# A change to a kernel

A Trainium2 kernel in raw Bass for eight cores. Each change is traced through the code before it is run; then its result is given, and at the end why.

## The reference

~~~python
import math
import jax, jax.numpy as jnp
from jax import lax
import numpy as np
D_MODEL = 1024
BATCH = 8
SEQ = 2048
DEPTH = 2
F32 = jnp.float32
EPS = 1e-6
N_SUB = 3
D_FF = ((8 * D_MODEL // 3 + 127) // 128) * 128
FFN_RES_WEIGHT = 0.5
D_MIX = D_MODEL
POOL_WINDOWS = (2, 4, 8, 16)
N_POOL = len(POOL_WINDOWS)
POOL_WIDTH = D_MIX // 2
POOL_GD = POOL_WIDTH // N_POOL
SGU_WIDTH = D_MIX // 2
SGU_HEADS = 4
SGU_HD = SGU_WIDTH // SGU_HEADS
CHUNK = 128
SSM_WIDTH = D_MIX
SSM_GROUP = 16
SSM_GROUPS = SSM_WIDTH // SSM_GROUP
SSM_STATE = 64
DT_MIN = 1e-3
DT_MAX = 1e-1
N_EVEN = (DEPTH + 1) // 2
N_ODD = DEPTH // 2
kernel_name = 'hybrid_pool_sgu_s5_macaron_adaln'
def rmsnorm(x, g):
    xf = x.astype(F32)
    y = xf * lax.rsqrt(jnp.mean(xf * xf, axis=-1, keepdims=True) + EPS)
    return (y * g.astype(F32)).astype(x.dtype)
def sublayer(x, fn, mod_k, g_pre, g_post, res_weight):
    shift, scale, gate = mod_k[:, 0, None, :], mod_k[:, 1, None, :], mod_k[:, 2, None, :]
    h = rmsnorm(x, g_pre) * (1.0 + scale) + shift
    y = rmsnorm(fn(h), g_post)
    return x + res_weight * gate * y
def swiglu(h, w_in, w_out):
    a, b = jnp.split(h @ w_in, 2, axis=-1)
    return (jax.nn.silu(a) * b) @ w_out
def pool_mixer(a, w_group, ch_scale):
    s_len = a.shape[1]
    cs = jnp.cumsum(a.astype(F32), axis=1)
    pos = jnp.arange(1, s_len + 1, dtype=F32)[None, :, None]
    diffs = []
    for g, w in enumerate(POOL_WINDOWS):
        sl = slice(g * POOL_GD, (g + 1) * POOL_GD)
        c_g = cs[..., sl]
        lagged = jnp.pad(c_g, ((0, 0), (w, 0), (0, 0)))[:, :s_len]
        mean = (c_g - lagged) / jnp.minimum(pos, float(w))
        diffs.append(mean - a[..., sl].astype(F32))
    d = jnp.stack(diffs, axis=2).astype(a.dtype)
    y = jnp.einsum('bsgi,gio->bsgo', d, w_group)
    return y.reshape(a.shape) * ch_scale
def sgu_mixer(z, ln_g, ln_b, w_s, b_s):
    u, v = jnp.split(z, 2, axis=-1)
    bsz, s_len, _ = u.shape
    vf = v.astype(F32).reshape(bsz, s_len, SGU_HEADS, SGU_HD)
    mu = jnp.mean(vf, axis=-1, keepdims=True)
    var = jnp.mean(jnp.square(vf - mu), axis=-1, keepdims=True)
    vn = ((vf - mu) * lax.rsqrt(var + EPS)).reshape(bsz, s_len, SGU_WIDTH) * ln_g + ln_b
    vn = vn.astype(u.dtype).reshape(bsz, s_len // CHUNK, CHUNK, SGU_HEADS, SGU_HD)
    causal = jnp.tril(jnp.ones((CHUNK, CHUNK), dtype=bool))
    w = jnp.where(causal[None], w_s, 0.0)
    s = jnp.einsum('hts,bcshd->bcthd', w, vn) + b_s.T[None, None, :, :, None]
    return u * s.reshape(bsz, s_len, SGU_WIDTH)
def s5_mixer(u, lam_re, lam_im, b_re, b_im, c_re, c_im, d_skip, log_dt, w_glu):
    bsz, s_len, _ = u.shape
    lam = lax.complex(lam_re.astype(F32), lam_im.astype(F32))
    dt = jnp.exp(log_dt.astype(F32))[:, None]
    lam_bar = jnp.exp(lam * dt)
    bmat = lax.complex(b_re.astype(F32), b_im.astype(F32))
    b_bar = ((lam_bar - 1.0) / lam)[..., None] * bmat
    cmat = lax.complex(c_re.astype(F32), c_im.astype(F32))
    uf = u.astype(F32)
    ug = uf.reshape(bsz, s_len, SSM_GROUPS, SSM_GROUP).astype(jnp.complex64)
    bu = jnp.einsum('gpn,bsgn->bsgp', b_bar, ug)
    a_seq = jnp.broadcast_to(lam_bar, (1, s_len) + lam_bar.shape)
    def combine(left, right):
        a_l, x_l = left
        a_r, x_r = right
        return a_r * a_l, a_r * x_l + x_r
    _, states = lax.associative_scan(combine, (a_seq, bu), axis=1)
    y = jnp.einsum('gnp,bsgp->bsgn', cmat, states).real.reshape(bsz, s_len, SSM_WIDTH)
    y = y + d_skip.astype(F32) * uf
    g = jax.nn.gelu(y).astype(u.dtype)
    a, b = jnp.split(g @ w_glu, 2, axis=-1)
    return a * jax.nn.sigmoid(b)
def setup_inputs(seed: int = 0) -> dict:
    key = jax.random.key(seed)
    ks = iter(jax.random.split(key, 32))
    def nrm(shape, scale):
        return jax.random.normal(next(ks), shape, F32) * scale
    D = D_MODEL
    x = nrm((BATCH, SEQ, D), 1.0)
    c = nrm((BATCH, D), 1.0)
    ada_w = nrm((DEPTH, D, N_SUB * 3 * D), 0.5 * D ** -0.5)
    ada_b = nrm((DEPTH, N_SUB * 3 * D), 0.02)
    norm_pre = 1.0 + nrm((DEPTH, N_SUB, D), 0.02)
    norm_post = 1.0 + nrm((DEPTH, N_SUB, D), 0.02)
    ffn_w_in = nrm((DEPTH, 2, D, 2 * D_FF), D ** -0.5)
    ffn_w_out = nrm((DEPTH, 2, D_FF, D), D_FF ** -0.5)
    ab_w_in = nrm((N_EVEN, D, POOL_WIDTH + 2 * SGU_WIDTH), D ** -0.5)
    pool_w = nrm((N_EVEN, N_POOL, POOL_GD, POOL_GD), POOL_GD ** -0.5)
    pool_scale = 1.0 + nrm((N_EVEN, POOL_WIDTH), 0.1)
    sgu_ln_g = 1.0 + nrm((N_EVEN, SGU_WIDTH), 0.02)
    sgu_ln_b = nrm((N_EVEN, SGU_WIDTH), 0.02)
    sgu_w = nrm((N_EVEN, SGU_HEADS, CHUNK, CHUNK), 0.5 * CHUNK ** -0.5)
    sgu_b = 1.0 + nrm((N_EVEN, SGU_HEADS, CHUNK), 0.02)
    ab_w_out = nrm((N_EVEN, POOL_WIDTH + SGU_WIDTH, D), (POOL_WIDTH + SGU_WIDTH) ** -0.5)
    ssm_w_in = nrm((N_ODD, D, SSM_WIDTH), D ** -0.5)
    n_idx = jnp.arange(SSM_STATE, dtype=F32)
    ssm_lam_re = -0.5 + nrm((N_ODD, SSM_GROUPS, SSM_STATE), 0.01)
    ssm_lam_im = jnp.pi * n_idx + nrm((N_ODD, SSM_GROUPS, SSM_STATE), 0.01)
    ssm_b_re = nrm((N_ODD, SSM_GROUPS, SSM_STATE, SSM_GROUP), (2 * SSM_GROUP) ** -0.5)
    ssm_b_im = nrm((N_ODD, SSM_GROUPS, SSM_STATE, SSM_GROUP), (2 * SSM_GROUP) ** -0.5)
    ssm_c_re = nrm((N_ODD, SSM_GROUPS, SSM_GROUP, SSM_STATE), SSM_STATE ** -0.5)
    ssm_c_im = nrm((N_ODD, SSM_GROUPS, SSM_GROUP, SSM_STATE), SSM_STATE ** -0.5)
    ssm_d = nrm((N_ODD, SSM_WIDTH), 1.0)
    ssm_log_dt = jax.random.uniform(next(ks), (N_ODD, SSM_GROUPS), F32,
                                    math.log(DT_MIN), math.log(DT_MAX))
    ssm_w_glu = nrm((N_ODD, SSM_WIDTH, 2 * D), SSM_WIDTH ** -0.5)
    return {'x': x, 'c': c, 'ada_w': ada_w, 'ada_b': ada_b,
            'norm_pre': norm_pre, 'norm_post': norm_post,
            'ffn_w_in': ffn_w_in, 'ffn_w_out': ffn_w_out,
            'ab_w_in': ab_w_in, 'pool_w': pool_w, 'pool_scale': pool_scale,
            'sgu_ln_g': sgu_ln_g, 'sgu_ln_b': sgu_ln_b, 'sgu_w': sgu_w, 'sgu_b': sgu_b,
            'ab_w_out': ab_w_out, 'ssm_w_in': ssm_w_in,
            'ssm_lam_re': ssm_lam_re, 'ssm_lam_im': ssm_lam_im,
            'ssm_b_re': ssm_b_re, 'ssm_b_im': ssm_b_im,
            'ssm_c_re': ssm_c_re, 'ssm_c_im': ssm_c_im,
            'ssm_d': ssm_d, 'ssm_log_dt': ssm_log_dt, 'ssm_w_glu': ssm_w_glu}
def reference(x, c, ada_w, ada_b, norm_pre, norm_post, ffn_w_in, ffn_w_out,
              ab_w_in, pool_w, pool_scale, sgu_ln_g, sgu_ln_b, sgu_w, sgu_b, ab_w_out,
              ssm_w_in, ssm_lam_re, ssm_lam_im, ssm_b_re, ssm_b_im, ssm_c_re, ssm_c_im,
              ssm_d, ssm_log_dt, ssm_w_glu):
    cond = jax.nn.silu(c)
    for l in range(DEPTH):
        mod = (cond @ ada_w[l] + ada_b[l]).reshape(-1, N_SUB, 3, D_MODEL)
        i = l // 2
        x = sublayer(x, lambda h: swiglu(h, ffn_w_in[l, 0], ffn_w_out[l, 0]),
                     mod[:, 0], norm_pre[l, 0], norm_post[l, 0], FFN_RES_WEIGHT)
        if l % 2 == 0:
            def mix(h):
                z = h @ ab_w_in[i]
                y_a = pool_mixer(z[..., :POOL_WIDTH], pool_w[i], pool_scale[i])
                y_b = sgu_mixer(jax.nn.gelu(z[..., POOL_WIDTH:]), sgu_ln_g[i], sgu_ln_b[i],
                                sgu_w[i], sgu_b[i])
                return jnp.concatenate([y_a, y_b], axis=-1) @ ab_w_out[i]
        else:
            def mix(h):
                return s5_mixer(h @ ssm_w_in[i], ssm_lam_re[i], ssm_lam_im[i],
                                ssm_b_re[i], ssm_b_im[i], ssm_c_re[i], ssm_c_im[i],
                                ssm_d[i], ssm_log_dt[i], ssm_w_glu[i])
        x = sublayer(x, mix, mod[:, 1], norm_pre[l, 1], norm_post[l, 1], 1.0)
        x = sublayer(x, lambda h: swiglu(h, ffn_w_in[l, 1], ffn_w_out[l, 1]),
                     mod[:, 2], norm_pre[l, 2], norm_post[l, 2], FFN_RES_WEIGHT)
    return x
~~~

## The kernel

This version passes the check below. Parts that the changes do not touch are left out, as marked.

~~~python
import contextlib
import numpy as np
import concourse.bass as bass
import concourse.mybir as mybir
from concourse.bass_utils import run_bass_kernel_spmd
F32 = mybir.dt.float32
BF16 = mybir.dt.bfloat16
AF = mybir.ActivationFunctionType
ALU = mybir.AluOpType
D = 1024
S = 2048
HS = 1024
DFF = 2816
NM = 22
EPS = 1e-6
ENGS = ("pe", "act", "dve", "pool", "sp")
ORDER = [(0, 0, 0.5), (0, 1, 1.0), (0, 2, 0.5), (1, 0, 0.5), (1, 1, 1.0), (1, 2, 0.5)]
GRAN = 256
SLACK = 700.0
TABLE_SET = {AF.Silu: "silu", AF.Sin: "silu", AF.Ln: "nle", AF.Exp: "nle", AF.Gelu_apprx_tanh: "gelu", AF.Sigmoid: "sig"}
# ... lines 21 to 43 left out
class View:
    def __init__(self, ap, key, n, space, f32, far=False):
        self.ap, self.key, self.n, self.space, self.f32, self.far = ap, key, n, space, f32, far
class Prog:
    def __init__(self, nc):
        self.nc = nc
        self.ops = []
# ... lines 51 to 56 left out
        for name, lo, hi in keys:
            out.extend((name, g) for g in range(lo // GRAN, (hi + GRAN - 1) // GRAN))
        return out
    def op(self, eng, fn, reads=(), writes=(), chan=None, cost=100.0, cls=1, fset=None, nbytes=0, batch=None, tgt=0.0, after=(), slack=SLACK):
# ... lines 61 to 106 left out
        ops = self.ops
# ... lines 108 to 170 left out
    def emit(self, final_wait_eng="sp"):
        nc = self.nc
        ops = [self.ops[i] for i in self.seq]
# ... lines 174 to 211 left out
        with contextlib.ExitStack() as st:
            esem = {e: st.enter_context(nc.semaphore("s_" + e)) for e in ENGS}
            csem = {c: st.enter_context(nc.semaphore("c_%d" % i)) for i, c in enumerate(total)}
            block = st.enter_context(nc.Block())
            def make(e):
                def body(eng):
                    for o in ops:
                        if o["eng"] != e:
                            continue
                        for key, val in waits[o["i"]]:
                            if key[0] == "chan":
                                eng.wait_ge(csem[key[1]], val)
                            else:
                                eng.wait_ge(esem[key[1]], self.ops[val]["cnt"])
# ... lines 226 to 239 left out
class Sb:
# ... lines 241 to 243 left out
    def view(self, off, dims, f32, p0, np_):
        sz = 4 if f32 else 2
        if off % sz:
            raise ValueError("alignment")
        w = self.nbytes // sz
        e = off // sz
        lo = e + sum(min(0, s * (c - 1)) for s, c in dims)
        hi = e + sum(max(0, s * (c - 1)) for s, c in dims) + 1
        if lo < 0 or hi > w:
            raise ValueError("%s: %d to %d of %d" % (self.name, lo, hi, w))
        ap = bass.AP(self.h[f32], p0 * w + e, [[w, np_]] + [list(d) for d in dims])
# ... lines 255 to 261 stand in the diff
        return self.view(off, dims, False, p0, np_)
def build():
    nc = bass.Bass("TRN2", target_bir_lowering=False)
    def din(name, shape):
        return nc.dram_tensor(name, list(shape), F32, kind="ExternalInput").ap()
    d_x = din("xT", [D, S])
    d_c = din("cB", [128, 1024])
    d_ada = din("ada_r", [2, 72, 128, 1024])
    d_adab = din("adab_r", [128, 2, 72])
    d_npre = din("npre_r", [128, 2, 3, 8])
    d_npost = din("npost_r", [128, 2, 3, 8])
    d_win = din("win_r", [2, 2, NM, 128, 2048])
    d_wout = din("wout_r", [2, 2, 8, 128, NM * 128])
    d_abp = din("abp_r", [2, 128, 2048])
    d_abu = din("abu_r", [2, 128, 2048])
    d_abv = din("abv_r", [2, 128, 2048])
    d_about = din("about_r", [4, 128, 2048])
    d_poolw = din("poolw_r", [128, 512])
# ... lines 280 to 297 left out
    Ud = [nc.dram_tensor("Ud_scr%d" % p, [8192, 128], BF16, kind="Internal").ap() for p in range(2)]
    Yd = [nc.dram_tensor("Yd_scr%d" % p, [8192, 128], BF16, kind="Internal").ap() for p in range(2)]
# ... lines 300 to 303 left out
    Xs = [nc.dram_tensor("Xs_scr%d" % p, [1024, 1024], F32, kind="Internal").ap() for p in range(2)]
    Ad = nc.dram_tensor("Ad_scr", [128, 672], F32, kind="Internal").ap()
    d_out = nc.dram_tensor("outT", [D, S], F32, kind="ExternalOutput").ap()
    st = contextlib.ExitStack()
    with st:
        def sb(name, nbytes):
            return Sb(st.enter_context(nc.sbuf_tensor(name, [128, nbytes // 4], F32)), name, nbytes)
        NRING = 5
        X = sb("xT_sb", 65536)
        U = sb("Ureg", 45056)
        Y = sb("Yreg", 32768)
        H = [sb("HA", 16384), sb("HB", 16384)]
        RING = sb("ring", NRING * 4096)
        SQ = sb("sqt", 2048)
        RS = sb("rstd", 8192)
        COND = sb("cond", 2048)
        CST = sb("consts", 3840)
        ps_t = st.enter_context(nc.psum_tensor("ps", [128, 4096], F32))
        ps_h = {True: ps_t, False: ps_t.bitcast(BF16)}
        def PS(bank, col=0, dims=((1, 512),), f32=True, p0=0, np_=128):
            w = 4096 if f32 else 8192
            per = w // 8
            ap = bass.AP(ps_h[f32], p0 * w + bank * per + col, [[w, np_]] + [list(d) for d in dims])
            n = 1
            for _, c in dims:
                n *= c
            hi = col + sum(s * (c - 1) for s, c in dims)
            return View(ap, ("ps", bank * GRAN, (bank + hi // per + 1) * GRAN), n, "ps", f32)
        P = Prog(nc)
        def keys(*views):
            return [v.key for v in views if isinstance(v, View)]
# ... lines 335 to 339 left out
        def mm(o, l, r, start=True, stop=True, cls=0, after=(), slack=SLACK):
            P.op("pe", lambda e: e.matmul(o.ap, l.ap, r.ap, start=start, stop=stop), reads=keys(l, r), writes=keys(o),
                 cost=max(0.8 * l.n, r.n / 2.4 + 2.2) * (4 if r.f32 else 1), cls=cls, after=after, slack=slack)
        def tr(o, i, ident, cls=-1):
            P.op("pe", lambda e: e.transpose(o.ap, i.ap, ident.ap), reads=keys(i, ident), writes=keys(o), cost=120.0, cls=cls, slack=2500.0)
        def act(o, i, func, bias=0.0, scale=1.0, cls=1, after=()):
            r, w = rw([o], [i, bias, scale])
            c = 186.0 + 0.833 * i.n + (93.0 if isinstance(bias, View) else 0) + (93.0 if isinstance(scale, View) else 0)
            if i.far or o.far:
                c += 0.85 * i.n
            P.op("act", lambda e: e.activation(out=o.ap, in_=i.ap, func=func, bias=raw(bias), scale=raw(scale)),
                 reads=r, writes=w, cost=c, cls=cls, fset=TABLE_SET.get(func), after=after)
        def tt(o, a, b, op, cls=1):
            r, w = rw([o], [a, b])
            P.op("dve", lambda e: e.tensor_tensor(out=o.ap, in0=a.ap, in1=b.ap, op=op), reads=r, writes=w,
                 cost=(a.n * (1.75 if o.far else 1.0) + 151) / 0.96, cls=cls)
        def stt(o, a, s, b, op0, op1, cls=1):
            r, w = rw([o], [a, s, b])
            P.op("dve", lambda e: e.scalar_tensor_tensor(out=o.ap, in0=a.ap, scalar=raw(s), in1=b.ap, op0=op0, op1=op1),
                 reads=r, writes=w, cost=(a.n + 200) / 0.96, cls=cls)
        def ts(o, a, s1, s2, op0, op1=None, cls=1):
            r, w = rw([o], [a, s1, s2])
            if op1 is None:
                fn = lambda e: e.tensor_scalar(out=o.ap, in0=a.ap, scalar1=raw(s1), scalar2=None, op0=op0)
            else:
                fn = lambda e: e.tensor_scalar(out=o.ap, in0=a.ap, scalar1=raw(s1), scalar2=raw(s2), op0=op0, op1=op1)
            P.op("dve", fn, reads=r, writes=w, cost=(a.n / 2 + 151) / 0.96, cls=cls)
# ... lines 367 to 369 left out
        def cp(o, a, cls=1):
            r, w = rw([o], [a])
            P.op("dve", lambda e: e.tensor_copy(out=o.ap, in_=a.ap), reads=r, writes=w, cost=(a.n / 2 + 151) / 0.96, cls=cls)
        def ms(o, val, cls=1):
            P.op("dve", lambda e: e.memset(o.ap, val), writes=keys(o), cost=(o.n + 100) / 0.96, cls=cls)
        def dma(q, o, i, chan, batch, nbytes, reads=(), writes=(), cls=1, tgt=0.0, after=()):
            P.op(q, lambda e: e.dma_start(out=raw(o), in_=raw(i)), reads=list(reads) + keys(i), writes=list(writes) + keys(o),
                 chan=chan, batch=batch, cost=530.0 if q == "pool" else 400.0, nbytes=nbytes, cls=cls, tgt=tgt, after=after)
# ... lines 378 to 388 left out
        o_inv, o_psc, o_lng, o_lnb = const(64), const(16), const(16), const(16)
        o_bn, o_mv, o_ln = const(192), const(256), const(128)
        o_carry = const(256)
        ones = CST.b(o_ones, [[1, 128]])
# ... lines 393 to 396 left out
        def modc(s, i, n=1):
            v = CST.f(o_mod + (s * 24 + i) * 4, [[1, n]])
            return own(v, "mod0", i, n) if s == 0 else v
        def gsc(s, k, n=1):
            v = CST.f(o_gs + (s * 8 + k) * 4, [[1, n]])
            return own(v, "gs0", k, n) if s == 0 else v
        coefc = lambda s, k, n=1: CST.f(o_coef + (s * 8 + k) * 4, [[1, n]])
        x_at = lambda k, t, n=512: X.f((t // HS) * 32768 + k * 4096 + (t % HS) * 4, [[1, n]])
        h_at = lambda p, k, t, n=512: H[p].b(k * 2048 + t * 2, [[1, n]])
        y_at = lambda k, nn, n=512, yb=None: (yb or Y).f(k * 4096 + nn * 2048, [[1, n]])
# ... lines 407 to 409 left out
        def bat():
            batch_n[0] += 1
            return batch_n[0]
        def ring_load(src, n, f32=False, after=()):
            if f32:
                s = NRING - 1
            else:
                s = ring_n[0] % (NRING - 1)
                ring_n[0] += 1
            v = (RING.f if f32 else RING.b)(s * 4096, [[1, n]])
            dma("sp" if f32 else "pool", v, src, ("ring", s, f32), bat(), 128 * n * 4, after=after)
            return s
        rb = lambda s, off, n=128: RING.b(s * 4096 + off * 2, [[1, n]])
# ... lines 423 to 426 left out
        def load_x(n, after=()):
# ... lines 428 to 432 left out
        def mod_tile(s, mt, slot_view):
            l, sub, _ = ORDER[s]
            o = modc(s, mt)
            P.op("dve", lambda e: e.scalar_tensor_tensor(out=slot_view.ap, in0=slot_view.ap, scalar=1.0, in1=COND.b(0, [[1, 1024]]).ap,
                                                         op0=ALU.mult, op1=ALU.mult, accum_out=o.ap),
                 reads=keys(slot_view, COND.b(0, [[1, 1024]])), writes=keys(slot_view, o), cost=1400.0, cls=0)
# ... lines 439 to 448 left out
        bs = bat()
        for o_, src, n in ((o_adab, d_adab, 144), (o_npre, d_npre, 48), (o_npost, d_npost, 48), (o_inv, d_invfix, 16),
                           (o_psc, d_pscale, 4), (o_lng, d_lng, 4), (o_lnb, d_lnb, 4)):
            dims = [[72, 2], [1, 72]] if n == 144 else ([[24, 2], [8, 3], [1, 8]] if n == 48 else [[1, n]])
# ... lines 453 to 474 left out
        def mod_feed(rate):
            mod_acc[0] += rate
            while mod_queue and (mod_acc[0] >= 1.0 or mod_queue[0][1] in ("a", "b")):
                s_, mt = mod_queue.pop(0)
                if mt == "a":
                    mod_fin(s_, 0)
                elif mt == "b":
                    mod_fin(s_, 1)
                else:
                    l, sub, _ = ORDER[s_]
                    slot = ring_load(d_ada[l, sub * 24 + mt], 1024, f32=True)
                    mod_tile(s_, mt, RING.f(slot * 4096, [[1, 1024]]))
                    mod_acc[0] -= 1.0
        def mod_need(s_, part):
            while (s_, part) in mod_queue:
                mod_acc[0] = max(mod_acc[0], 0.0)
# ... lines 491 to 497 stand in the diff
            sq_n[0] += 1
            return SQ.b((sq_n[0] % 2) * 1024, [[1, n]])
        def stat(chain, i, bank, acc, q, slack=SLACK, after=()):
            if not chain or i >= 6:
                if chain and i == 6:
                    plus(q, acc, q)
# ... lines 504 to 509 stand in the diff
                pre_stats(s, p, nn)
            for nn in range(2):
                pre_rstd(nn)
            for nn in range(2):
                pre_h(s, p, nn, yb)
        def pre_stats(s, p, nn, slot=None, after=()):
            chain = (s, p) in PRE_CHAIN
# ... lines 517 to 523 stand in the diff
            act(r, PS(6 + nn), AF.Ln, bias=EPS)
            act(r, r, AF.Exp, scale=-0.5, cls=-2)
# ... lines 526 to 533 stand in the diff
            for t, n, bk in blocks:
                r2[t] = RS.f(t * 4, [[1, n]])
                act(r2[t], PS(4 + bk, 0, [[1, n]]), AF.Ln, bias=EPS)
                act(r2[t], r2[t], AF.Exp, scale=-0.5, cls=-2)
# ... lines 538 to 558 stand in the diff
            l, sub, _ = ORDER[s]
            f = 0 if sub == 0 else 1
            if s == 0 and p == 0 and lo == 0:
                slots = [ring_load(d_win[l, f, m], 2048, after=[ada_dma[(9, 12, 14, 15)[m]]]) for m in range(4)]
                for i in range(8):
                    nn, m = i // 4, i % 4
                    pa = (i % 2) * 2
                    if i == 3:
                        pre_stats(0, 0, 1, slot=lambda k: U.b(36864 + k * 1024, [[1, 512]]), after=[last[0], mark[1] - 1])
                        pre_rstd(1)
                        pre_h(0, 0, 1)
                    for which, bank in ((0, pa), (1, pa + 1)):
                        for k in range(8):
                            mm(PS(bank), rb(slots[m], k * 256 + which * 128), h_at(p, k, nn * 512), start=(k == 0), stop=(k == 7))
                    last[0] = len(P.ops) - 1
                    act(u_at(m, nn), PS(pa), AF.Silu, cls=0)
                    tt(u_at(m, nn), PS(pa + 1), u_at(m, nn), ALU.mult, cls=0)
                    mark.append(len(P.ops) - 1)
                    if nn:
                        mod_feed(feed)
                return
            for m in range(lo, hi):
                slot = ring_load(d_win[l, f, m], 2048)
                for nn in range(2):
                    pa, pb = nn * 2, nn * 2 + 1
                    for which, bank in ((0, pa), (1, pb)):
                        for k in range(8):
                            mm(PS(bank), rb(slot, k * 256 + which * 128), h_at(p, k, nn * 512), start=(k == 0), stop=(k == 7))
# ... lines 587 to 593 stand in the diff
                base = (j % 2) * 2
                for half in range(2):
                    slot = ring_load(d_wout[l, f, j, :, half * 1408:(half + 1) * 1408], 1408)
                    for nn in range(2):
# ... lines 598 to 611 stand in the diff
            for t, n, bk in ((0, 512, 0), (512, 256, 1), (768, 256, 2)):
                bk = 4 + bk
                for j in range(8):
# ... lines 615 to 621 stand in the diff
                    acc = RS.f(t * 4, [[1, n]])
                    q = stat_to((s, p) in POST_CHAIN, j, acc, n)
                    tt(q, PS(bank, 0, [[1, n]]), y, ALU.mult, cls=0)
                    if t == 0 and j < 6:
                        load_last(10 + j, [len(P.ops) - 1])
                    stat((s, p) in POST_CHAIN, j, PS(bk, 0, [[1, n]]), acc, q, slack=SLACK + 1.0)
                post_norm(s, p, store=True, blocks=((t, n, bk - 4),))
        PI = float(np.pi)
        def s5_setup():
            b1 = bat()
            so = {}
            off = [0]
            def alloc(nm, nbytes):
                so[nm] = off[0]
# ... lines 636 to 651 left out
            HB = H[1]
# ... lines 653 to 729 left out
            for pb in range(8):
                ptab = lambda d, im, n: Y.f(so["pw"] + (im * 9 + d) * 128 + pb * 16, [[1, 4], [32, n], [0, 16]])
                prev = lambda im: Y.f(so["pwr"] + im * 1024 + pb * 16, [[1, 4], [32, 8], [0, 16]])
                src = lambda o, n: Y.f(o + pb * 256, [[16, 4], [0, n], [1, 16]])
# ... lines 734 to 749 left out
                for pp in range(4):
                    for g2 in range(2):
                        p0 = g2 * 64
                        pair = pb * 4 + pp
                        o = PS(4 + g2, pp * 128, [[1, 128]], p0=0, np_=32)
                        lr = Y.f(o_b + pair * 64, [[1, 32]], p0, 64)
                        li = Y.f(o_b + 4096 + pair * 64, [[1, 32]], p0, 64)
                        mm(o, lr, Y.f(so["cpr"] + pp * 576, [[1, 128]], p0, 64), start=True, stop=False, cls=-1)
                        mm(o, li, Y.f(so["cpi"] + pp * 576, [[1, 128]], p0, 64), start=False, stop=True, cls=-1)
                for g2 in range(2):
                    ko = o_k + 224 + g2 * 480
                    act(HB.b(ko, [[480, 4], [1, 128]], 0, 16), PS(4 + g2, 0, [[128, 4], [1, 128]], np_=16), AF.Copy, cls=2)
                    tt(HB.b(ko, [[480, 4], [1, 16]], 0, 16), PS(4 + g2, 0, [[128, 4], [1, 16]], np_=16),
                       Y.f(o_dd + pb * 512 + g2 * 64, [[32, 4], [1, 16]], 0, 16), ALU.add, cls=2)
                dma("sp", Kd[:, pb * 1920:(pb + 1) * 1920], HB.b(o_k, [[1, 1920]], 0, 16), "s5k", bat(), 61440, writes=[("Kd", pb * 8 * GRAN, (pb + 1) * 8 * GRAN)])
            kv = Kd.rearrange("n (g e) -> n g e", e=240)
            tv = Td.rearrange("p (g c) -> p g c", c=128)
            bt = bat()
# ... lines 768 to 878 stand in the diff
            R, base, slots = (Y, 0, 8) if p == 0 else (U, 32768, 5)
            uv = Ud[p].rearrange("(m j q) c -> m q j c", j=8, q=128)
            for mt in range(8):
                if mt % 2 == 0:
                    slot = ring_load(d_ssmin[mt // 2], 2048)
                us = base + (mt % slots) * 2048
                for nn in range(2):
                    bank = (mt % 2) * 2 + nn
                    for k in range(8):
                        mm(PS(bank), rb(slot, k * 256 + (mt % 2) * 128), h_at(p, k, nn * 512), start=(k == 0), stop=(k == 7))
                    act(R.b(us + nn * 128, [[128, 8], [1, 64]]), PS(bank, 0, [[1, 8], [8, 64]]), AF.Copy, cls=0)
                dma("sp", uv[mt], R.b(us, [[128, 8], [1, 128]]), ("ud", mt), bat(), 262144,
                    writes=[("Ud%d" % p, mt * GRAN, (mt + 1) * GRAN)])
        spill_b = [None]
        def spill(p, ks=range(8), after=()):
            if ks[0] == 0:
                spill_b[0] = bat()
            b = spill_b[0]
            for k in ks:
                dma("sp", Xs[p][k * 128:(k + 1) * 128, :], X.f(p * 32768 + k * 4096, [[1, 1024]]), "spill", b, 524288, after=after,
                    writes=[("Xs", (p * 8 + k) * GRAN, (p * 8 + k + 1) * GRAN)])
        def reload(p, ks=range(8), after=()):
            for k in ks:
                dma("sp", X.f(p * 32768 + k * 4096, [[1, 1024]]), Xs[p][k * 128:(k + 1) * 128, :], ("rel", k), bat(), 524288, after=after,
                    reads=[("Xs", (p * 8 + k) * GRAN, (p * 8 + k + 1) * GRAN)])
        def s5(p):
# ... lines 905 to 915 left out
            def sphase(blk):
                xo = (blk % 2) * 8192
                for pp in range(8):
                    bank = 4 + (pp // 2) % 2
# ... lines 920 to 961 left out
            def yphase(blk):
# ... lines 963 to 977 left out
                dma("sp", yv[:, blk * 2:(blk + 1) * 2, :], X.b(ys, [[1024, 2], [1, 1024]]), ("yd", blk % 2), bat(), 524288,
                    writes=[("Yd%d" % p, blk * 2 * GRAN, (blk * 2 + 2) * GRAN)])
# ... lines 980 to 987 left out
        def load_g(p):
            gv = Yd[p].rearrange("(m j q) c -> m q j c", j=8, q=128)
            for k in range(8):
                dma("sp", H[0].b(k * 2048, [[128, 8], [1, 128]]), gv[k], ("g", k), bat(), 262144,
                    reads=[("Yd%d" % p, k * GRAN, (k + 1) * GRAN)])
        def glu(yb, each=None, chain=False):
            for j2 in range(8):
                slot = ring_load(d_glu[j2], 2048)
                for nn in range(2):
# ... lines 997 to 1002 left out
                    tt(y, PS(pa), y, ALU.mult, cls=0)
                    acc = RS.f(nn * 2048, [[1, 512]])
                    q = stat_to(chain, j2, acc)
                    act(q, y, AF.Square, cls=0)
                    if each is not None and nn == 1:
                        each(j2, [len(P.ops) - 1])
                    stat(chain, j2, PS(4 + nn), acc, q)
        pre_stats(0, 0, 0)
        pre_rstd(0)
        pre_h(0, 0, 0)
        win(0, 0, 0.5, 0, 4)
        s5_setup()
        load_x(2, [mark[2]])
        load_x(3, [mark[4]])
# ... lines 1017 to 1044 stand in the diff
        pre_norm(3, 0)
        wout(2, 1, 0.6)
        win(3, 0, 1.0)
        post_norm(2, 1)
        pre_norm(3, 1)
        wout(3, 0, 0.6)
        post_norm(3, 0)
        pre_norm(4, 0)
        for m in range(9):
            win(3, 1, 0.0, m, m + 1)
            if m < 8:
                spill(0, [m], [len(P.ops) - 1])
            mod_feed(1.0)
        ssm_in(0)
        s5(0)
        win(3, 1, 1.0, 9, NM)
        wout(3, 1, 0.0)
        post_norm(3, 1)
        pre_norm(4, 1)
        load_g(0)
        glu(U, lambda j, a: reload(0, [j], a))
        ssm_in(1)
        post_norm(4, 0, perm=True, yb=U)
        spill(0)
        pre_norm(5, 0)
# ... lines 1070 to 1076 stand in the diff
        post_norm(5, 0, store=True)
        for m in range(NM):
            win(5, 1, 0.0, m, m + 1)
            if m % 2 == 0 and m >= 2:
                load_last((m - 2) // 2, [len(P.ops) - 1])
        wout_last(5, 1)
        P.finish_batches()
        P.schedule()
        P.emit()
# ... lines 1086 to 1148 left out
~~~

## The check

Each version is built for the chip and then run in the instruction-level simulator with its race detector on. The run must end, and the outputs must be finite and agree with the reference within bounds. A version can fail by a data race, a semaphore race, a deadlock, NaN or inf, wrong values, a read of memory that it has not written, or a refusal by the build. The simulator fills memory that was never written with NaN and refuses most reads of bytes that still belong to an earlier tile.

## Change 1, to the kernel above

~~~diff
--- before.py
+++ after.py
@@ -255,7 +255,8 @@
         n = 1
         for _, c in dims:
             n *= c
-        return View(ap, (self.name, lo * sz, hi * sz), n, "sb", f32, abs(dims[-1][0]) * sz >= 32)
+        fine = 16 if self.name == "consts" else 1
+        return View(ap, (self.name, lo * sz * fine, hi * sz * fine), n, "sb", f32, abs(dims[-1][0]) * sz >= 32)
     def f(self, off, dims, p0=0, np_=128):
         return self.view(off, dims, True, p0, np_)
     def b(self, off, dims, p0=0, np_=128):
@@ -491,7 +492,7 @@
                 mod_feed(1.0)
         sq_n = [0]
         PRE_CHAIN = ()
-        POST_CHAIN = ()
+        POST_CHAIN = ((0, 0), (0, 1), (2, 0), (2, 1), (3, 0), (3, 1), (5, 1))
         def stat_to(chain, i, acc, n=512):
             if chain and i == 0:
                 return acc
@@ -504,6 +505,7 @@
                 mm(bank, ones, q, start=(i == (6 if chain else 0)), stop=(i == 7), cls=-1, slack=slack if not chain or slack > SLACK else 4000.0, after=after)
             elif i > 0:
                 plus(acc, acc, q)
+        ncls = [1]
         def pre_norm(s, p, yb=None):
             mod_need(s, "a")
             for nn in range(2):
@@ -517,7 +519,7 @@
             acc = RS.f(4096, [[1, 512]])
             for k in range(8):
                 q = acc if chain and k == 0 else (RS.b(6144 + (k % 2) * 1024, [[1, 512]]) if slot is None else slot(k))
-                act(q, x_at(k, p * HS + nn * 512), AF.Square, after=after)
+                act(q, x_at(k, p * HS + nn * 512), AF.Square, after=after, cls=ncls[0])
                 stat(chain, k, PS(6 + nn), acc, q, after=after)
         def pre_rstd(nn):
             r = RS.f(4096 + nn * 2048, [[1, 512]])
@@ -526,8 +528,8 @@
         def pre_h(s, p, nn, yb=None):
             r = RS.f(4096 + nn * 2048, [[1, 512]])
             for k in range(8):
-                tt(y_at(k, nn, yb=yb), x_at(k, p * HS + nn * 512), r, ALU.mult)
-                act(h_at(p, k, nn * 512), y_at(k, nn, yb=yb), AF.Identity, bias=modc(s, k), scale=gsc(s, k))
+                tt(y_at(k, nn, yb=yb), x_at(k, p * HS + nn * 512), r, ALU.mult, cls=ncls[0])
+                act(h_at(p, k, nn * 512), y_at(k, nn, yb=yb), AF.Identity, bias=modc(s, k), scale=gsc(s, k), cls=ncls[0])
         def post_norm(s, p, perm=False, store=False, yb=None, blocks=((0, 512, 0), (512, 512, 1))):
             mod_need(s, "b")
             r2 = {}
@@ -538,21 +540,25 @@
             for t, n, bk in blocks:
                 for k in range(8):
                     y = (yb or Y).f(k * 4096 + t * 4, [[1, n]])
-                    stt(y, y, coefc(s, k), r2[t], ALU.mult, ALU.mult)
+                    stt(y, y, coefc(s, k), r2[t], ALU.mult, ALU.mult, cls=ncls[0])
                     if perm:
                         xv = X.f(p * 32768 + k * 4096 + t // 128 * 4, [[1, 4], [8, 128]])
                         tt(xv, xv, (yb or Y).f(k * 4096 + t * 4, [[128, 4], [1, 128]]), ALU.add)
                     else:
                         xv = x_at(k, p * HS + t, n)
-                        tt(xv, xv, y, ALU.add)
+                        tt(xv, xv, y, ALU.add, cls=ncls[0])
                     if store:
                         dma("sp", d_out[k * 128:(k + 1) * 128, p * HS + t:p * HS + t + n], xv, ("out", p), 0, 512 * n,
                             writes=[("out", (k * 8 + p * 4 + t // 256) * GRAN, (k * 8 + p * 4 + (t + n) // 256) * GRAN)])
-        def evac(bank, j, nn, chain=False):
-            act(y_at(j, nn), PS(bank), AF.Copy, cls=0)
+        def evac(bank, j, nn, chain=False, yb=None, on_act=False):
+            y = y_at(j, nn, yb=yb)
+            act(y, PS(bank), AF.Copy, cls=0)
             acc = RS.f(nn * 2048, [[1, 512]])
             q = stat_to(chain, j, acc)
-            tt(q, PS(bank), y_at(j, nn), ALU.mult, cls=0)
+            if on_act:
+                act(q, PS(bank), AF.Square, cls=0)
+            else:
+                tt(q, PS(bank), y, ALU.mult, cls=0)
             stat(chain, j, PS(4 + nn), acc, q)
         last = [None]
         def win(s, p, feed, lo=0, hi=NM):
@@ -587,7 +593,7 @@
                     act(u_at(m, nn), PS(pa), AF.Silu, cls=0)
                     tt(u_at(m, nn), PS(pb), u_at(m, nn), ALU.mult, cls=0)
                 mod_feed(feed)
-        def wout(s, p, feed, each=None):
+        def wout(s, p, feed, each=None, mid=None):
             l, sub, _ = ORDER[s]
             f = 0 if sub == 0 else 1
             for j in range(8):
@@ -598,14 +604,18 @@
                         for kk in range(11):
                             m = half * 11 + kk
                             mm(PS(base + nn), rb(slot, kk * 128), u_at(m, nn), start=(m == 0), stop=(m == NM - 1))
+                    if mid is not None and half == 0:
+                        mid(j * 2, 2 - base)
                 for nn in range(2):
                     evac(base + nn, j, nn, (s, p) in POST_CHAIN)
                 if each is not None:
                     each(j, [len(P.ops) - 2])
+                if mid is not None:
+                    mid(j * 2 + 1, base)
                 mod_feed(feed)
-        place = [(H[0], i * 2816) for i in range(5)] + [(X, i * 2816) for i in range(11)]
+        place = lambda i: (H[0], i * 2816) if i < 5 else (X, (i - 5) * 2816)
         def load_last(i, after):
-            buf, off = place[i]
+            buf, off = place(i)
             dma("pool", buf.b(off, [[1, 1408]]), d_wout[1, 1, i // 2, :, i % 2 * 1408:(i % 2 + 1) * 1408], ("wl", i), bat(), 720896, after=after)
         def wout_last(s, p):
             cnt = 0
@@ -615,7 +625,7 @@
                     bank = cnt % 4
                     cnt += 1
                     for m in range(NM):
-                        buf, off = place[j * 2 + m // 11]
+                        buf, off = place(j * 2 + m // 11)
                         mm(PS(bank, 0, [[1, n]]), buf.b(off + (m % 11) * 256, [[1, 128]]), U.b(m * 2048 + t * 2, [[1, n]]), start=(m == 0), stop=(m == NM - 1))
                     y = Y.f(j * 4096 + t * 4, [[1, n]])
                     act(y, PS(bank, 0, [[1, n]]), AF.Copy, cls=0)
@@ -768,111 +778,167 @@
             for j in range(8):
                 dma("sp", tv[j * 16:(j + 1) * 16], kv[:, :, (7 - j) * 16:(7 - j) * 16 + 128], "s5t", bt, 524288, cls=2,
                     reads=[("Kd", 0, 64 * GRAN)], writes=[("Td", j * GRAN, (j + 1) * GRAN)])
-        UO = 32768
-        o_A, o_W0, o_W1, o_d, o_E, o_wm, o_pw = UO, UO + 2304, UO + 4608, UO + 6912, UO + 7936, UO + 9984, UO + 11008
-        yc = lambda p, k, t, n=512: U.b(p * 16384 + k * 2048 + t * 2, [[1, n]])
-        poolw = lambda g: U.b(o_pw + g * 256, [[1, 128]])
-        wm = lambda hd: U.b(o_wm + hd * 256, [[1, 128]])
         pscale = lambda g: CST.f(o_psc + g * 4, [[1, 1]])
         lng = lambda hd: CST.f(o_lng + hd * 4, [[1, 1]])
-        lnb = lambda hd: CST.f(o_lnb + hd * 4, [[1, 1]])
         halo = lambda g: CST.f(o_halo + g * 64, [[1, 16]])
+        HA, HB_ = H[0], H[1]
+        M_V = [(X, 0), (Y, 0)]
+        M_YC = [(X, 16384), (HA, 0)]
+        M_W = [(HB_, 0), (U, 32768)]
+        M_C = [(HB_, 8192), (U, 40704)]
+        M_BN = [(HB_, 12288), (U, 32768 + 6912)]
+        def at(m, p, off, dims, f32=False):
+            r, o = m[p]
+            return (r.f if f32 else r.b)(o + off, dims)
+        yc = lambda p, k, t, n=512: at(M_YC, p, k * 2048 + t * 2, [[1, n]])
+        poolw = lambda p, g: at(M_C, p, 3072 + g * 256, [[1, 128]])
+        wm = lambda p, hd: at(M_C, p, 2048 + hd * 256, [[1, 128]])
+        vhat = lambda p, tc, hd: at(M_V, p, tc * 1024 + hd * 256, [[1, 128]])
         def mixer0_prep():
             b = bat()
-            sg, bs, tri = U.f(16384, [[1, 512]]), U.f(18432, [[1, 512]]), U.f(20480, [[1, 128]])
+            sg, bs, tri = X.f(24576, [[1, 512]]), X.f(26624, [[1, 512]]), X.f(28672, [[1, 128]])
             dma("sp", sg, d_sguw, "m0", b, 262144)
             dma("sp", bs, d_bsb, "m0", b, 262144)
             dma("sp", tri, d_tri, "m0", b, 65536)
-            dma("pool", U.b(o_pw, [[1, 512]]), d_poolw, "poolw", bat(), 262144)
-            tt(U.b(o_wm, [[128, 4], [1, 128]]), U.f(16384, [[128, 4], [1, 128]]), U.f(20480, [[0, 4], [1, 128]]), ALU.mult)
-            mm(PS(7), ones, U.b(o_wm, [[1, 512]]), cls=-1)
+            dma("pool", at(M_C, 0, 3072, [[1, 512]]), d_poolw, "poolw", bat(), 262144)
+            tt(at(M_C, 0, 2048, [[128, 4], [1, 128]]), X.f(24576, [[128, 4], [1, 128]]), X.f(28672, [[0, 4], [1, 128]]), ALU.mult)
+            mm(PS(7), ones, at(M_C, 0, 2048, [[1, 512]]), cls=-1)
             lb = CST.f(o_ln, [[1, 4]])
             ts(lb, CST.f(o_lnb, [[1, 4]]), 1024.0, None, ALU.mult)
             for hd in range(4):
-                stt(U.f(o_E + hd * 512, [[1, 128]]), PS(7, hd * 128, [[1, 128]]), CST.f(o_ln + hd * 4, [[1, 1]]),
-                    U.f(18432 + hd * 512, [[1, 128]]), ALU.mult, ALU.add)
+                stt(at(M_C, 0, hd * 512, [[1, 128]], True), PS(7, hd * 128, [[1, 128]]), CST.f(o_ln + hd * 4, [[1, 1]]),
+                    X.f(26624 + hd * 512, [[1, 128]]), ALU.mult, ALU.add)
             for g in range(4):
                 ms(halo(g), 0.0)
-        def vhat(p, tc, hd):
-            return (Y.b(16384 + tc * 1024 + hd * 256, [[1, 128]]) if p == 0 else H[0].b(tc * 1024 + hd * 256, [[1, 128]]))
-        def abin_v(p):
-            slots = [ring_load(d_abv[i], 2048) for i in range(2)]
-            for tc in range(8):
-                bank = tc % 4
+        def mixer0_copy():
+            dma("sp", at(M_C, 1, 0, [[1, 1024]], True), at(M_C, 0, 0, [[1, 1024]], True), "m0c", bat(), 524288)
+        own_w = {"v": (Y, 16384, d_abv), "p": (X, 16384, d_abp), "u": (Y, 24576, d_abu)}
+        pair = [0]
+        def mixer0_weights(nm, i):
+            r, o, src = own_w[nm]
+            dma("pool", r.b(o + i * 4096, [[1, 2048]]), src[i], ("mw", nm, i), bat(), 1048576)
+        m_slots = {}
+        def weights(p, nm, i, off, n):
+            if p == 0:
+                r, o, _ = own_w[nm]
+                return r.b(o + i * 4096 + off * 2, [[1, n]])
+            return rb(m_slots[nm, i], off, n)
+        def need(p, nm, i):
+            if p == 1 and (nm, i) not in m_slots:
+                m_slots[nm, i] = ring_load(own_w[nm][2][i], 2048)
+        def abin_v(p, tcs):
+            need(p, "v", 0)
+            need(p, "v", 1)
+            for tc in tcs:
+                bank = tc % 4 if p else pair[0] + tc % 2
                 for k in range(8):
-                    mm(PS(bank), h_at(p, k, tc * 128, 128), RING.b(slots[k // 4] * 4096 + (k % 4) * 1024, [[1, 512]]), start=(k == 0), stop=(k == 7))
-                act(Y.f(tc * 2048, [[1, 512]]), PS(bank), AF.Gelu_apprx_tanh, cls=0)
+                    mm(PS(bank), h_at(p, k, tc * 128, 128), weights(p, "v", k // 4, (k % 4) * 512, 512), start=(k == 0), stop=(k == 7))
+                act(at(M_V, p, tc * 2048, [[1, 512]], True), PS(bank), AF.Gelu_apprx_tanh, cls=0)
                 for hd in range(4):
-                    v = Y.f(tc * 2048 + hd * 512, [[1, 128]])
-                    bn = CST.f(o_bn + (tc % 2) * 96 + hd * 24, [[1, 6]])
-                    mv = CST.f(o_mv + (tc * 4 + hd) * 8, [[1, 2]])
-                    P.op("dve", lambda e, v=v, bn=bn: e.bn_stats(out=bn.ap, in_=v.ap), reads=keys(v), writes=keys(bn), cost=250.0)
-                    P.op("dve", lambda e, mv=mv, bn=bn: e.bn_aggr(out=mv.ap, in_=bn.ap), reads=keys(bn), writes=keys(mv), cost=120.0)
-            rs = CST.f(o_ln, [[1, 32]])
-            act(rs, CST.f(o_mv + 4, [[2, 32]]), AF.Ln, bias=EPS)
+                    v = at(M_V, p, tc * 2048 + hd * 512, [[1, 128]], True)
+                    bn = at(M_BN, p, (tc * 4 + hd) * 24, [[1, 6]], True)
+                    P.op("dve", lambda e, v=v, bn=bn: e.bn_stats(out=bn.ap, in_=v.ap), reads=keys(v), writes=keys(bn), cost=292.0)
+        def v_norm(p):
+            st = lambda i: at(M_BN, p, i * 4, [[6, 32]], True)
+            mu, rs = CST.f(o_mv, [[1, 32]]), CST.f(o_ln, [[1, 32]])
+            d = CST.f(o_mv + 128, [[1, 32]])
+            tt(mu, st(1), st(4), ALU.add)
+            tt(d, st(1), st(4), ALU.subtract)
+            tt(rs, st(2), st(5), ALU.add)
+            tt(d, d, d, ALU.mult)
+            stt(rs, d, 32.0, rs, ALU.mult, ALU.add)
+            act(rs, rs, AF.Ln, scale=1.0 / 128.0, bias=EPS)
             act(rs, rs, AF.Exp, scale=-0.5, cls=-2)
+            stt(mu, mu, -0.5, rs, ALU.mult, ALU.mult)
             for tc in range(8):
                 for hd in range(4):
                     i = tc * 4 + hd
-                    ts(vhat(p, tc, hd), Y.f(tc * 2048 + hd * 512, [[1, 128]]), CST.f(o_mv + i * 8, [[1, 1]]), CST.f(o_ln + i * 4, [[1, 1]]),
-                       ALU.subtract, ALU.mult)
-        def pool(p):
-            slot = None
-            for g in range(4):
-                if g % 2 == 0:
-                    slot = ring_load(d_abp[g // 2], 2048)
-                w = (2, 4, 8, 16)[g]
+                    act(vhat(p, tc, hd), at(M_V, p, tc * 2048 + hd * 512, [[1, 128]], True), AF.Identity,
+                        bias=CST.f(o_mv + i * 4, [[1, 1]]), scale=CST.f(o_ln + i * 4, [[1, 1]]))
+        def pool_mm(p, g, nn, dst):
+            need(p, "p", g // 2)
+            bank = (g % 2) * 2 + nn if p else pair[0] + nn
+            for k in range(8):
+                mm(PS(bank), weights(p, "p", g // 2, k * 256 + (g % 2) * 128, 128), h_at(p, k, nn * 512), start=(k == 0), stop=(k == 7))
+            act(dst, PS(bank), AF.Copy, cls=0)
+        def pool_out(p, g, nn, cur, a, fix=False):
+            w = (2, 4, 8, 16)[g]
+            d = lambda n: at(M_W, p, 6912 if p == 0 else 4608, [[1, n]])
+            stt(d(512), cur(0, 512), 1.0 / w, a(0, 512), ALU.mult, ALU.subtract)
+            if fix:
+                f = cur(0, w - 1)
+                tt(f, f, CST.f(o_inv, [[1, w - 1]]), ALU.mult)
+                tt(d(w - 1), f, a(0, w - 1), ALU.subtract)
+            mm(PS(6 + nn), poolw(p, g), d(512), cls=-1)
+            act(yc(p, g, nn * 512), PS(6 + nn), AF.Identity, scale=pscale(g), cls=0)
+        def pool0(g, nns):
+            w = (2, 4, 8, 16)[g]
+            buf = lambda b, t, n: at(M_W, 0, b * 2304 + 64 + t * 4, [[1, n]], True)
+            for nn in nns:
+                cp(buf(0, -16, 16), halo(g), cls=0)
+                pool_mm(0, g, nn, buf(0, 0, 512))
+                cp(halo(g), buf(0, 496, 16), cls=0)
+                cur, lo = 0, -16
+                for i, sh in enumerate((1, 2, 4, 8)):
+                    if sh >= w:
+                        break
+                    lo += sh
+                    nx = 1 + i % 2
+                    tt(buf(nx, lo, 512 - lo), buf(cur, lo, 512 - lo), buf(cur, lo - sh, 512 - lo), ALU.add)
+                    cur = nx
+                pool_out(0, g, nn, lambda t, n: buf(cur, t, n), lambda t, n: buf(0, t, n), fix=(nn == 0))
+        def pool1(g):
+            w = (2, 4, 8, 16)[g]
+            buf = lambda b, t, n: at(M_W, 1, b * 2304 + 64 + t * 4, [[1, n]], True)
+            edge = lambda t, n: CST.f(o_bn + 64 + t * 4, [[1, n]])
+            for nn in range(2):
+                a = lambda t, n: Y.f(16384 + g * 4096 + nn * 2048 + t * 4, [[1, n]])
+                cur = None
+                for i, sh in enumerate((1, 2, 4, 8)):
+                    if sh >= w:
+                        break
+                    nx = i % 2
+                    lo = -16 + 2 * sh - 1
+                    if i == 0 and nn == 0:
+                        cp(edge(-16, 16), halo(g))
+                        cp(edge(0, 1), a(0, 1))
+                        tt(buf(0, -15, 16), edge(-15, 16), edge(-16, 16), ALU.add)
+                        tt(buf(0, 1, 511), a(1, 511), a(0, 511), ALU.add)
+                    elif i == 0:
+                        tt(buf(0, -15, 527), a(-15, 527), a(-16, 527), ALU.add)
+                    else:
+                        tt(buf(nx, lo, 512 - lo), buf(cur, lo, 512 - lo), buf(cur, lo - sh, 512 - lo), ALU.add)
+                    cur = nx
+                pool_out(1, g, nn, lambda t, n: buf(cur, t, n), a)
+        def abin_u(p, gs):
+            for g in gs:
+                need(p, "u", g // 2)
                 for nn in range(2):
-                    bank = (g % 2) * 2 + nn
+                    bank = (g % 2) * 2 + nn if p else pair[0] + nn
                     for k in range(8):
-                        mm(PS(bank), rb(slot, k * 256 + (g % 2) * 128), h_at(p, k, nn * 512), start=(k == 0), stop=(k == 7))
-                    cp(U.f(o_A, [[1, 16]]), halo(g), cls=0)
-                    act(U.f(o_A + 64, [[1, 512]]), PS(bank), AF.Copy, cls=0)
-                    cp(halo(g), U.f(o_A + 2048, [[1, 16]]), cls=0)
-                    cur, lo = o_A, 0
-                    for i, sh in enumerate((1, 2, 4, 8)):
-                        if sh >= w:
-                            break
-                        nx = (o_W0, o_W1)[i % 2]
-                        lo += sh
-                        n = 528 - lo
-                        tt(U.f(nx + lo * 4, [[1, n]]), U.f(cur + lo * 4, [[1, n]]), U.f(cur + (lo - sh) * 4, [[1, n]]), ALU.add, cls=0)
-                        cur = nx
-                    stt(U.b(o_d, [[1, 512]]), U.f(cur + 64, [[1, 512]]), 1.0 / w, U.f(o_A + 64, [[1, 512]]), ALU.mult, ALU.subtract, cls=0)
-                    if p == 0 and nn == 0:
-                        f = U.f(cur + 64, [[1, w - 1]])
-                        tt(f, f, CST.f(o_inv, [[1, w - 1]]), ALU.mult, cls=0)
-                        tt(U.b(o_d, [[1, w - 1]]), f, U.f(o_A + 64, [[1, w - 1]]), ALU.subtract, cls=0)
-                    mm(PS(6 + nn), poolw(g), U.b(o_d, [[1, 512]]), cls=-1)
-                    act(yc(p, g, nn * 512), PS(6 + nn), AF.Identity, scale=pscale(g), cls=0)
-        def abin_u(p):
-            for g in range(4):
-                if g % 2 == 0:
-                    slot = ring_load(d_abu[g // 2], 2048)
-                for nn in range(2):
-                    bank = (g % 2) * 2 + nn
-                    for k in range(8):
-                        mm(PS(bank), rb(slot, k * 256 + (g % 2) * 128), h_at(p, k, nn * 512), start=(k == 0), stop=(k == 7))
+                        mm(PS(bank), weights(p, "u", g // 2, k * 256 + (g % 2) * 128, 128), h_at(p, k, nn * 512), start=(k == 0), stop=(k == 7))
                     act(yc(p, 4 + g, nn * 512), PS(bank), AF.Gelu_apprx_tanh, cls=0)
-        def sgu(p):
-            for hd in range(4):
+        def sgu(p, hds=range(4)):
+            for hd in hds:
                 for nn in range(2):
                     bank = 6 + nn
                     for q in range(4):
-                        mm(PS(bank, q * 128, [[1, 128]]), vhat(p, nn * 4 + q, hd), wm(hd), cls=-1)
+                        mm(PS(bank, q * 128, [[1, 128]]), vhat(p, nn * 4 + q, hd), wm(p, hd), cls=-1)
                     stt(PS(bank, 0, [[128, 4], [1, 128]]), PS(bank, 0, [[128, 4], [1, 128]]), lng(hd),
-                        U.f(o_E + hd * 512, [[0, 4], [1, 128]]), ALU.mult, ALU.add)
+                        at(M_C, p, hd * 512, [[0, 4], [1, 128]], True), ALU.mult, ALU.add)
                     o = yc(p, 4 + hd, nn * 512)
                     tt(o, PS(bank), o, ALU.mult)
-        def about(p):
+        a_slot = [None]
+        def about(p, yb, feed):
             for j in range(8):
                 if j % 2 == 0:
-                    slot = ring_load(d_about[j // 2], 2048)
+                    a_slot[0] = ring_load(d_about[j // 2], 2048)
                 base = (j % 2) * 2
                 for nn in range(2):
                     for k in range(8):
-                        mm(PS(base + nn), rb(slot, k * 256 + (j % 2) * 128), yc(p, k, nn * 512), start=(k == 0), stop=(k == 7))
-                    evac(base + nn, j, nn)
+                        mm(PS(base + nn), rb(a_slot[0], k * 256 + (j % 2) * 128), yc(p, k, nn * 512), start=(k == 0), stop=(k == 7))
+                    evac(base + nn, j, nn, yb=yb, on_act=True)
+                mod_feed(feed)
         o_T, o_B, o_C, o_At = 0, 4096, 8192, 12288
         o_tmp, o_xb, o_u8 = 16384, 20480, 24576
         def ssm_in(p):
@@ -1017,28 +1083,51 @@
         pre_norm(0, 1)
         win(0, 0, 0.5, 4, NM)
         wout(0, 0, 1.0)
-        win(0, 1, 1.0)
         post_norm(0, 0)
         pre_norm(1, 0)
-        wout(0, 1, 1.0)
+        for m in range(NM):
+            win(0, 1, 1.0 if m < 5 else 0.25, m, m + 1)
+            if 8 <= m < 16:
+                spill(0, [m - 8], [len(P.ops) - 1])
+            if m in (12, 14):
+                mixer0_weights("v", m // 2 - 6)
+            if m in (17, 19):
+                mixer0_weights("u", (m - 17) // 2)
         mixer0_prep()
+        between = [lambda: (mixer0_weights("p", 0), abin_v(0, (0, 1))), lambda: (mixer0_weights("p", 1), abin_v(0, (2, 3))), lambda: abin_v(0, (4, 5)), lambda: (abin_v(0, (6, 7)), v_norm(0)),
+                   lambda: pool0(0, (0,)), lambda: (pool0(0, (1,)), abin_u(0, (0,))), lambda: pool0(1, (0,)), lambda: (pool0(1, (1,)), abin_u(0, (1,))),
+                   lambda: pool0(2, (0,)), lambda: (pool0(2, (1,)), abin_u(0, (2,))), lambda: (pool0(3, (0,)), sgu(0, (0,))),
+                   lambda: (pool0(3, (1,)), abin_u(0, (3,))), lambda: sgu(0, (1,)), lambda: sgu(0, (2, 3)), lambda: None, lambda: None]
+        def mid(i, base):
+            pair[0] = base
+            between[i]()
+        wout(0, 1, 1.5, mid=mid)
+        mixer0_copy()
+        ncls[0] = 0
         post_norm(0, 1)
         pre_norm(1, 1)
-        abin_v(0)
-        pool(0)
-        abin_u(0)
-        abin_v(1)
-        pool(1)
-        sgu(0)
-        about(0)
-        abin_u(1)
-        post_norm(1, 0)
-        sgu(1)
-        pre_norm(2, 0)
-        about(1)
-        win(2, 0, 1.0)
-        post_norm(1, 1)
-        pre_norm(2, 1)
+        ncls[0] = 1
+        reload(0, range(4))
+        about(0, U, 1.0)
+        reload(0, range(4, 8))
+        abin_v(1, range(8))
+        post_norm(1, 0, yb=U)
+        abin_u(1, range(4))
+        for g in range(4):
+            for nn in range(2):
+                pool_mm(1, g, nn, Y.f(16384 + g * 4096 + nn * 2048, [[1, 512]]))
+        H.reverse()
+        pre_norm(2, 0, yb=U)
+        v_norm(1)
+        for m in range(NM):
+            win(2, 0, 1.0, m, m + 1)
+            if m < 8 and m % 2 == 0:
+                pool1(m // 2)
+                sgu(1, (m // 2,))
+            if m == 10:
+                about(1, None, 0.0)
+                post_norm(1, 1)
+                pre_norm(2, 1)
         wout(2, 0, 0.6)
         win(2, 1, 1.0)
         post_norm(2, 0)
@@ -1070,7 +1159,7 @@
         s5(1)
         win(5, 0, 1.0)
         load_g(1)
-        glu(X)
+        glu(X, chain=True)
         post_norm(4, 1, perm=True, yb=X)
         pre_norm(5, 1, yb=X)
         wout(5, 0, 0.0, lambda j, a: reload(0, [j], a))
~~~

### Trace

1. The hunks, in order.
 - `view`: keys of "consts" are scaled by 16, so a granule is 16 bytes there.
 - `POST_CHAIN` gains seven entries. They use RS 0 to 4096, SQ and banks 4 and 5.
 - `ncls[0]` replaces a class in `pre_stats`, `pre_h` and `post_norm`.
 - `evac` takes `yb` and `on_act`; `wout` takes `mid`; `place` becomes a function.
 - The mixer moves: `M_V`, `M_YC`, `M_W`, `M_C`, `M_BN` lie in X, Y, HA, HB and U. `own_w` puts half 0's weights at Y 16384, X 16384 and Y 24576. `v_norm`, `pool0` and `pool1` are new, and `sgu`, `abin_u` and `about` take new arguments.
 - The driver spills X half 0 in `win(0, 1)`, runs half 0's mixer inside `wout(0, 1)`, reloads X, reverses H, and places half 1's mixer in `win(2, 0)`.
 - `glu(X, chain=True)`.

2. Consts keys. Both ends are multiplied by 16, and the list rounds `hi` up, so a 4-byte column covers one granule. Does any overlapping pair get disjoint granules? No: overlapping bytes share a 16-byte granule, and the scaling is uniform. Keys that `own` makes are in left-out lines.

3. Post chain. With chain, j = 0 writes `acc` directly, j = 1 to 5 run `plus(acc, acc, q)`, j = 6 runs `plus(q, acc, q)` and a matmul with start, and j = 7 a matmul with stop. All eight terms are counted once. Could `acc` be overwritten by an `r2` that shares RS 0 to 4096? In program order `post_norm(0, 0)` comes before `wout(0, 1)`, `post_norm(2, 1)` before `wout(3, 0)`, and `post_norm(1, 1)` before `wout(2, 0)`. Each user finishes before the next begins, and the keys name the bytes. Closed for the printed users.

4. `evac` with `on_act`: `act(q, PS(bank), AF.Square, cls=0)` reads PSUM and writes SBUF on ScalarE, which the Trainium skill's PSUM page allows. Legal.

5. `mid` banks. At j = 0, `base` is 0; after half 0 the call is `mid(0, 2)`, so the mixer uses banks 2 and 3 while 0 and 1 are open. After the evacuation `mid(1, 0)` uses 0 and 1. At j = 7, `base` is 2 and the halves use 0 then 2. `pool_out` and `sgu` use 6 and 7, and the statistics use 4 and 5. No open group is hit.

6. v and u weights in Y. v lies at 16384 to 24576 and u at 24576 to 32768. `wout(0, 1)` evacuates j to Y from j·4096, so j = 4 is the first to hit v and j = 6 the first to hit u. v is last read in `between[3]` (j = 1). u is last read in `between[11]`, called after j = 5's evacuation. Both are read before they are overwritten.

7. `M_V[0]` is X 0 to 16384, and `vhat` is written into the same space at 256·i while the source is at 512·i. For i = 1 the write is 256 to 512, and source 1 is at 512 to 1024; source 0 has been read. No unread source is overwritten. The last, i = 31, writes 7936 to 8192. Closed.

8. p weights in X. `"p": (X, 16384, d_abp)` gives tile 0 the bytes 16384 to 20480 and tile 1 the bytes 20480 to 24576. `M_YC = [(X, 16384), (HA, 0)]` gives `yc(0, k, t)` the bytes from 16384 + k·2048 + t·2. Do the two live at the same time?
 `between[0]` and `between[1]` load tiles 0 and 1. `between[4]` is `pool0(0, (0,))`: `pool_mm` reads tile 0, and then `act(yc(p, g, nn * 512), PS(6 + nn), ...)` writes `yc(0, 0, 0)`, 512 bf16 values, bytes 16384 to 17408.
 `between[5]` is `pool0(0, (1,))`. Its matmuls read `weights(p, "p", 0, k * 256, 128)` at bytes 16384 + k·512. For k = 0 that is 16384 to 16640 and for k = 1 it is 16896 to 17152. Both now hold group 0's pooled output.

9. Can anything restore or divert those reads? `need` acts only if `p == 1`, so half 0 has no ring copy. `mixer0_weights("p", 0)` is called once, before the overwrite. The Sb name and byte keys agree, so the printed keys make the later matmul a read after the write: the order is kept, and the wrong bytes are read in every schedule that honours it. There is no race here.

10. The rest of the pool loop. After group 0's second half, 16384 to 18432 holds output, so group 1's first half reads k = 0 to 3 overwritten; its second half reads k = 0 to 5 overwritten, since `yc(0, 1, 0)` takes 18432 to 19456. Groups 2 and 3 repeat this with tile 1 at 20480, where `yc(0, 2)` begins.

11. Size of the error. The weights have scale about 1/32, and `pscale` times a pooled difference is of order one, so the replaced rows carry values some tens of times too large into `pool_mm`. The bytes are finite bf16 numbers. The wrong pre-activations pass to `yc`, into `about(0)`, and into the halo that half 1 uses. The post norm rescales but does not restore direction.

12. Half 1's copies. `M_C[1]` spans U 40704 to 44800, `M_BN[1]` 39680 to 40448 and `M_W[1]` 32768 to 38400; they are disjoint. `win(2, 0)` reaches U 32768 only at m = 16, after `pool1` and `sgu` at m = 0, 2, 4 and 6. Closed.

13. `pool1` edges. For nn = 0, `edge(-16, 16)` comes from the halo and `edge(0, 1)` from `a(0, 1)`, so `buf(0)` is written from -15 to 511. The next level starts at -13 and reads from -15. Every byte read was written.

14. X round trip. `spill` covers k = 0 to 7 at m = 8 to 15, after `post_norm(0, 0)`. `reload(0, range(4))` replaces X 0 to 16384 after `vhat`'s last use, and the second reload follows `about(0)`, the last reader of `yc(0)`. `H.reverse()` leaves HA, where `yc(1)` lies, as H[1], and `pre_norm(2, 0)` fills HB. Closed.

15. Weighing. Most new placements close. The overlap of `own_w["p"]` with `M_YC[0]` is certain: three of each two-group tile's four matmul passes read overwritten weights. The data are written, finite and ordered, so no race, NaN or build refusal follows from it. The forecast is a finished run whose outputs differ from the reference.

Verdict before the run: it gives wrong values (chance of passing: 4 in 100).

### Result

The version gave wrong values.

~~~text
output 0 (8, 2048, 1024): relative error 2.969e-01 (under 2e-2 is asked for); farthest at (2, 381, 572): 1.623433232307434 for -4.9850921630859375
~~~

## Trying a fix

Step 8 found it: `own_w["p"]` shares X 16384 to 24576 with `M_YC[0]`. The relative error 2.969e-01 is the finite wrong data this predicts. X 8192 to 16384 is unused once `v_norm(0)` has packed `vhat` below 8192, so both loads move there and after it.

~~~diff
--- before.py
+++ after.py
@@ -813,5 +813,5 @@
         def mixer0_copy():
             dma("sp", at(M_C, 1, 0, [[1, 1024]], True), at(M_C, 0, 0, [[1, 1024]], True), "m0c", bat(), 524288)
-        own_w = {"v": (Y, 16384, d_abv), "p": (X, 16384, d_abp), "u": (Y, 24576, d_abu)}
+        own_w = {"v": (Y, 16384, d_abv), "p": (X, 8192, d_abp), "u": (Y, 24576, d_abu)}
         pair = [0]
         def mixer0_weights(nm, i):
@@ -1095,5 +1095,6 @@
                 mixer0_weights("u", (m - 17) // 2)
         mixer0_prep()
-        between = [lambda: (mixer0_weights("p", 0), abin_v(0, (0, 1))), lambda: (mixer0_weights("p", 1), abin_v(0, (2, 3))), lambda: abin_v(0, (4, 5)), lambda: (abin_v(0, (6, 7)), v_norm(0)),
+        between = [lambda: abin_v(0, (0, 1)), lambda: abin_v(0, (2, 3)), lambda: abin_v(0, (4, 5)),
+                   lambda: (abin_v(0, (6, 7)), v_norm(0), mixer0_weights("p", 0), mixer0_weights("p", 1)),
                    lambda: pool0(0, (0,)), lambda: (pool0(0, (1,)), abin_u(0, (0,))), lambda: pool0(1, (0,)), lambda: (pool0(1, (1,)), abin_u(0, (1,))),
                    lambda: pool0(2, (0,)), lambda: (pool0(2, (1,)), abin_u(0, (2,))), lambda: (pool0(3, (0,)), sgu(0, (0,))),
~~~

The two tiles fill X 8192 to 16384, beside `vhat` at 0 to 8192 and `yc` from 16384. Their loads follow the last read of the v values, and their last use in `between[11]` precedes `reload(0, range(4))`. The list keeps sixteen entries and each channel one load. The new risk is a wait of `pool0` on the later loads, which the byte keys order. A second value fault hidden by the first remains possible. Chance of passing: 88 in 100.

The patched version passed the check.

The run confirms that the outputs agree with the reference within the bounds with the pool weights at X 8192 to 16384 and both loads after `v_norm(0)`; the patched version was not run on a chip. This cures the fault, and the mixer stays inside `wout(0, 1)`. It gives up issuing those loads during `abin_v`. No second printed overlap needed mending. The move of the offset and the move of the loads were tested only together.

## Why change 1 failed

The rule is that weights in a fixed place must be read for the last time before anything writes their bytes, unless they are loaded again. It comes from the code: `pool0` reads each tile in four passes and writes `yc` between them, and `need` reloads nothing for half 0.

The older passing kernel kept these weights in ring slots and `yc` in U, apart. A chip would also be harmed: the program itself orders the overwrite before the read.

The trace in hindsight. One detail proves false: step 1 gives the new chains banks 4 and 5, but the entry `(5, 1)` is used by `wout_last`, whose `bk = 4 + bk` takes banks 4, 5 and 6. It plays no part in this failure. Step 1 is also too short on half 1's mixer: only `pool1`, `sgu(1, ...)` and `about(1, ...)` stand inside the loop over `win(2, 0)`, while `abin_v(1, ...)`, `abin_u(1, ...)`, the `pool_mm(1, ...)` calls and `v_norm(1)` come before it. Step 8 decided it. Recounted, step 10 holds. The farthest element, at position 381, fits: group 1's first half is already damaged, though group 0's is not.

Step 11's "some tens of times too large" is an estimate that the message does not measure. Step 9 relies on dependency code in `op` that is left out, step 2 leaves `own`'s keys open, and step 12 needs `u_at`, which is not printed. The patched version passes with the other placements unchanged, which supports steps 6, 7, 12 and 14 in the simulator.

To carry over. When weights move from ring slots to a fixed place in a reused buffer, list the byte ranges of every other view of that buffer and compare the weights' last read with the first write into those bytes after their load. Dependency keys can preserve the order of an overwrite without making it right.
